# A change to a kernel

A Trainium2 kernel in raw Bass. Each change is traced through the code before it is run; then its result is given, and at the end why.

## The inputs

From the reference program:

~~~python
D_MODEL = 1024
BATCH = 1
SEQ = 256
DEPTH = 2
N_A = DEPTH // 2
N_B = DEPTH - N_A
N_DENSE = (DEPTH + 1) // 2
N_MOE = DEPTH // 2
HEAD_DIM = 128
N_HEADS_A = D_MODEL // HEAD_DIM
N_KV_HEADS_A = 2
GROUP_A = N_HEADS_A // N_KV_HEADS_A
N_IDX_HEADS = 8
IDX_DIM = 64
MAX_TOPK = 256
N_HEADS_B = D_MODEL // HEAD_DIM
ROPE_THETA = 500000.0
ROT_FRAC = 4
Q_BLOCK = 128
NORM_EPS = 1e-6
D_FF = 2816
N_EXPERTS = 8
TOP_K_EXPERTS = 2
A_Q = N_HEADS_A * HEAD_DIM
A_K = N_KV_HEADS_A * HEAD_DIM
A_V = N_KV_HEADS_A * HEAD_DIM
A_QI = N_IDX_HEADS * IDX_DIM
A_KI = IDX_DIM
A_WI = N_IDX_HEADS
A_IN = A_Q + A_K + A_V + A_QI + A_KI + A_WI
A_SPLITS = (A_Q, A_Q + A_K, A_Q + A_K + A_V, A_Q + A_K + A_V + A_QI, A_Q + A_K + A_V + A_QI + A_KI)
KV_B = 2 * N_HEADS_B * HEAD_DIM
kernel_name = "yoco_dsa_stickbreaking_moe_block"
_drawn_inputs = setup_inputs
def setup_inputs(seed: int = 0) -> dict:
    key = jax.random.key(seed)
    ks = iter(jax.random.split(key, 32))
    def w(shape, fan_in):
        return jax.random.normal(next(ks), shape, jnp.float32) * (fan_in ** -0.5)
    def gain(shape):
        return 1.0 + 0.02 * jax.random.normal(next(ks), shape, jnp.float32)
    return {
        "x": jax.random.normal(next(ks), (BATCH, SEQ, D_MODEL), jnp.float32),
        "a_norm_w": gain((N_A, D_MODEL)),
        "a_w_in": w((N_A, D_MODEL, A_IN), D_MODEL),
        "a_q_norm_w": gain((N_A, HEAD_DIM)),
        "a_k_norm_w": gain((N_A, HEAD_DIM)),
        "a_w_out": w((N_A, A_Q, D_MODEL), A_Q),
        "kv_norm_w": gain((D_MODEL,)),
        "kv_w": w((D_MODEL, KV_B), D_MODEL),
        "b_norm_w": gain((N_B, D_MODEL)),
        "b_w_q": w((N_B, D_MODEL, N_HEADS_B * HEAD_DIM), D_MODEL),
        "b_w_out": w((N_B, N_HEADS_B * HEAD_DIM, D_MODEL), N_HEADS_B * HEAD_DIM),
        "ffn_norm_w": gain((DEPTH, D_MODEL)),
        "dense_w_gate_up": w((N_DENSE, D_MODEL, 2 * D_FF), D_MODEL),
        "dense_w_down": w((N_DENSE, D_FF, D_MODEL), D_FF),
        "moe_router_w": w((N_MOE, D_MODEL, N_EXPERTS), D_MODEL),
        "moe_w_gate_up": w((N_MOE, N_EXPERTS, D_MODEL, 2 * D_FF), D_MODEL),
        "moe_w_down": w((N_MOE, N_EXPERTS, D_FF, D_MODEL), D_FF),
    }
def setup_inputs(seed=0):
    import zlib
    import numpy as np
    out = dict(_drawn_inputs(seed))
    spreads = {}
    factors = {'a_q_norm_w': 3.475, 'a_k_norm_w': 3.697, 'kv_norm_w': 2.736, 'b_norm_w': 3.362}
    for name, (base, spread) in spreads.items():
        noise = np.random.default_rng([zlib.crc32(name.encode()), seed]).standard_normal(out[name].shape)
        drawn = base * np.exp(spread * noise) if base else spread * noise
        out[name] = __import__('jax').numpy.asarray(drawn.astype(out[name].dtype))
    for name, factor in factors.items():
        out[name] = (out[name] * factor).astype(out[name].dtype)
    return out
~~~

## The kernel

This version passes the check below. Parts that the changes do not touch are left out, as marked.

~~~python
import concourse.bass as bass
from concourse import mybir
from concourse.alu_op_type import AluOpType as ALU
from contextlib import ExitStack
P = 128
TOK = 256
NT = TOK // P
DM = 1024
KD = DM // P
HD = 128
NH = 8
NKV = 2
GROUP = NH // NKV
IH, ID = 8, 64
# ... lines 15 to 17 left out
F = 2816
FSTEP = 256
STEPS = F // FSTEP
NEXP = 8
SLOTS = 96
CHUNKS = -(-TOK // SLOTS)
JOBS = NEXP * CHUNKS
RING = 4
# ... lines 26 to 32 left out
K_ID, K_BEFORE, K_UPTO, K_ONES, K_IMASK, K_SLOT, K_COS, K_SIN = 0, 128, 256, 384, 512, 768, 864, 896
K_EPS, K_ROW, K_TOKEN = 928, 929, 945
K_HD_EPS = 947
K_END = 948
NORM_A, NORM_F0, NORM_F1, NORM_KV, NORM_B = range(5)
# ... lines 38 to 46 stand in the diff
            b_w_q, b_w_out, ffn_norm_w, dense_w_gate_up, dense_w_down, moe_router_w,
            moe_w_gate_up, moe_w_down, consts, out):
    f32, f32r, i32 = mybir.dt.float32, mybir.dt.float32r, mybir.dt.int32
    ACT = mybir.ActivationFunctionType
    AX = mybir.AxisListType
    ctx = ExitStack()
    with ctx:
        def sb(name, shape, dt=f32):
# ... lines 55 to 67 stand in the diff
        uT_in = dn_more[:, 0, :].rearrange("p (k t) -> p k t", k=KD)
        dn_hi = sb("dn_hi", [P, 2, DM], f32r)
        dn_lo = sb("dn_lo", [P, 2, DM], f32r)
        cst = sb("cst", [P, K_END])
        h = sb("h", [P, NT, DM])
        u = sb("u", [P, NT, DM])
        with nc.sbuf_tensor("e_mem", [P, 4096], f32) as e_mem:
# ... lines 75 to 96 left out
        gate_of = sb("gate_of", [P, NT, JOBS + 1])
# ... lines 98 to 102 left out
        x_rows = nc.dram_tensor("x_rows", (JOBS * SLOTS, DM), f32, kind="Internal").ap()
        y_rows = nc.dram_tensor("y_rows", (JOBS * SLOTS, DM), f32, kind="Internal").ap()
        ident, before, upto = cst[:, K_ID:K_ID + P], cst[:, K_BEFORE:K_BEFORE + P], cst[:, K_UPTO:K_UPTO + P]
        ones, imask = cst[:, K_ONES:K_ONES + P], cst[:, K_IMASK:K_IMASK + 2 * P]
# ... lines 107 to 144 left out
        sp = [two_heads(v) for v in (work[:, 0:768], work[:, 768:1536], work[:, 1536:2304], take(768))]
# ... lines 146 to 150 left out
        rs_diag = work[:, 2048:2304]
        d_raw = work[:, 1024:2048].rearrange("p (b f c) -> p b f c", b=2, f=2)
        def d_parts(i):
# ... lines 154 to 160 stand in the diff
        h_T = q_T
        route_T = work[0:NEXP, 0:TOK]
# ... lines 163 to 175 stand in the diff
        bank = [pair[i // 2][:, 512 * (i % 2):512 * (i % 2) + 512] for i in range(8)]
        ident_in, consts_in, rows_in, qkw_in, router_in = (sem(n) for n in
            ("ident_in", "consts_in", "rows_in", "qkw_in", "router_in"))
# ... lines 179 to 182 left out
        up_in = [sem(f"up_in{s}") for s in range(RING)]
        dn_in = [sem(f"dn_in{s}") for s in range(RING)]
        up_h, up_l, up_used = sem("up_h"), sem("up_l"), sem("up_used")
        dn_h, dn_l, dn_used = sem("dn_h"), sem("dn_l"), sem("dn_used")
# ... lines 187 to 200 left out
        o_ps, o_h, o_l = sem("o_ps"), sem("o_h"), sem("o_l")
# ... lines 202 to 209 left out
        routeT_ps, routeT_act, routeT_dve, total_ps = sem("routeT_ps"), sem("routeT_act"), sem("routeT_dve"), sem("total_ps")
        route_ps, route_top, route_exp, sel_done = sem("route_ps"), sem("route_top"), sem("route_exp"), sem("sel_done")
        rank_ps, jobs_known = sem("rank_ps"), sem("jobs_known")
        first_gather, first_u_act, first_u_dve = sem("first_gather"), sem("first_u_act"), sem("first_u_dve")
# ... lines 214 to 220 stand in the diff
        e_scatter, e_added, out_done = sem("e_scatter"), sem("e_added"), sem("out_done")
        y_out, y_saved, tick_done, tick_last = sem("y_out"), sem("y_saved"), sem("tick_done"), sem("tick_last")
        y_zero, y_cleared = sem("y_zero"), sem("y_cleared")
        y_in_first = [sem(f"y_in_first{t}") for t in range(NT)]
        y_in_second = [sem(f"y_in_second{t}") for t in range(NT)]
        row_step = sem("row_step")
        u_ready, x_cleared, x_out, m_x_in, x_free = (sem(n) for n in ("u_ready", "x_cleared", "x_out", "m_x_in", "x_free"))
        block = ctx.enter_context(nc.Block())
        def up_tile(n, cols=512):
            return up_ring[:, n % RING, 0:KD * cols].rearrange("p (k c) -> p k c", k=KD)
# ... lines 231 to 246 stand in the diff
            return dn_ring[:, s, :].rearrange("p (b n) -> p b n", b=2)
        def expert_dn_slot(m):
            return m % E_DN_RING
        def dn_ring_slot(m):
            return (STEPS + expert_dn_slot(m) - 2) % RING
# ... lines 252 to 262 left out
        def up_arrived(n):
            return 16 * sum(2 if T_DENSE <= m < T_DENSE + STEPS or m in (T_IN + 2, T_IN + 4) else 1 for m in range(n % RING, n + 1, RING))
# ... lines 265 to 274 stand in the diff
            return k * (16 * uses.count(expert_dn_slot(m))) + (before + 16 * uses[:m + 1].count(expert_dn_slot(m)))
        def tile_done(i, k):
            return k * E_UP + (2 * T_MOE + i + 1)
        def job_free(m, k):
# ... lines 279 to 288 stand in the diff
        def hidden_cols(g):
            return E_COLS[g] // 4
        def job_piece(first, i, p, k):
            return k * (2 * STEPS) + (2 * (first + i) + p)
        def buffer(ring, n, cols):
            return ring[:, n % 2, 0:cols]
        def raw_piece(n, cols=512):
            tile, part = tile_part(n)
# ... lines 297 to 303 left out
        def _(sp):
            for t in range(NT):
                sp.dma_start(h[:, t, :], x[0, P * t:P * t + P, :]).then_inc(x_in[t], 16)
            def columns(n, w, *blocks):
                if n >= RING:
                    sp.wait_ge(*((up_used, 2 * (n - RING + 1)) if n - RING < T_OUT else (up_l, split_end(n - RING))))
                src = w.rearrange("(k p) c -> p k c", p=P)
                cols, at = sum(size for _, size in blocks), 0
                for c0, size in blocks:
                    sp.dma_start(up_tile(n, cols)[:, :, at:at + size], src[:, :, c0:c0 + size]).then_inc(up_in[n % RING], 16)
# ... lines 314 to 318 left out
            sp.dma_start(cst[:, P:K_END], consts[:, P:K_END]).then_inc(consts_in, 16)
            for j in IN_TILES:
                columns(T_IN + j, a_w_in[0], *IN_TILES[j])
                if j == 2:
                    sp.dma_start(qk_w[:, 0, :], a_q_norm_w[0].partition_broadcast(P)).then_inc(qkw_in, 16)
                    sp.dma_start(qk_w[:, 1, :], a_k_norm_w[0].partition_broadcast(P)).then_inc(qkw_in, 16)
                    sp.dma_start(router[:, :, :], moe_router_w[0].rearrange("(k p) e -> p k e", p=P)).then_inc(router_in, 16)
# ... lines 326 to 329 left out
            for i in range(STEPS + DN_LATE):
                if i < STEPS:
                    n = T_DENSE + i
                    sp.wait_ge(*((up_used, 2 * (n - RING + 1)) if n - RING < T_OUT else (up_l, split_end(n - RING))))
                    for g in range(2):
                        sp.dma_start(ffn_up(n % RING)[:, :, g, :], dup[:, :, g, FSTEP * i:FSTEP * (i + 1)])\
                          .then_inc(up_in[n % RING], 16)
                m = i - DN_LATE
                if m == 0:
                    sp.wait_ge(o_ps, 2)
                if m >= RING:
                    sp.wait_ge(dn_l, 2 * (m - RING + 1))
                if m >= 0:
                    sp.dma_start(ffn_dn(m % RING), ddn[:, 2 * m:2 * m + 2, :]).then_inc(dn_in[m % RING], 16)
            for first, w, c0 in ((T_BQ, b_w_q[0], 0), (T_BK, kv_w, 0), (T_BV, kv_w, DM), (T_BO, b_w_out[0], 0)):
                for j in range(2):
                    columns(first + j, w, (c0 + 512 * j, 512))
# ... lines 347 to 358 stand in the diff
            sp.wait_ge(dn_used, 2 * STEPS)
            expert_dn(0, 0)
# ... lines 361 to 389 stand in the diff
            sp.wait_ge(jobs_known, 1)
            last_job = sp.value_load(n_last_job[0:1, 0:1], min_val=NEXP - 1, max_val=JOBS - 1)
            with sp.If(last_job > NEXP - 1):
# ... lines 393 to 397 left out
            for half in range(2):
                for t in range(NT):
                    c = slice(512 * half, 512 * half + 512)
                    sp.wait_ge(e_added, NT * half + t + 1)
                    sp.dma_start(out[0, P * t:P * t + P, c], h[:, t, c]).then_inc(out_done, 16)
            sp.wait_ge(out_done, 16 * 2 * NT)
        @block.tensor
        def _(pe):
# ... lines 406 to 444 left out
            pe.transpose(bank[0][:, 0:5 * KD], norm_rows[:, :], ident[0:5 * KD, 0:5 * KD]).then_inc(nw_ps, 1)
# ... lines 446 to 466 left out
            def project(j, t, ks=range(KD)):
                cols = sum(size for _, size in IN_TILES[j])
# ... lines 469 to 486 left out
            def index_scores(t, heads, first_bank):
                keys = P * (t + 1)
                for n, i in enumerate(heads):
                    part = slice(ID * (i % 2), ID * (i % 2) + ID)
# ... lines 491 to 494 left out
            def heads_T(n, ps):
                src = k_raw if n == 0 else q_heads(n - 1)
# ... lines 497 to 500 left out
            def logits(g):
# ... lines 502 to 507 left out
                for b in range(n // per_bank):
                    part = ps[:, keys * per_bank * b:keys * per_bank * (b + 1)].rearrange("p (i s) -> p i s", i=per_bank)
# ... lines 510 to 662 left out
            def sticks_kept(j):
                pe.wait_ge(sp_done, j + 1)
                for i in range(2):
                    ps, src = bank[2 * (j % 3) + i], sp[j][:, i, :]
# ... lines 667 to 725 left out
            for n in range(2 * T_BO, 2 * T_BO + 4):
# ... lines 727 to 739 left out
                mm.then_inc(up_used, 1)
# ... lines 741 to 752 left out
            pe.wait_ge(sel_done, 1)
            routed = rt[:, 5]
# ... lines 755 to 762 stand in the diff
                for k in range(KD):
                    c = SLOTS * (k % 2)
                    for t in range(NT):
                        mm = pe.matmul(bank[gather_bank[k // 2]][:, c:c + SLOTS], h[:, t, P * k:P * k + P], m_pick[:, t, :],
                                       start=(t == 0), stop=(t == NT - 1))
                    if k % 2 == 1:
                        mm.then_inc(first_gather if k < KD - 1 else e_gather, 1)
            def on_third(out, a, w, place, start, stop):
                return pe.matmul(out, a, w, start=start, stop=stop, tile_position=(0, THIRD * place), skip_group_check=True)
            def part_of(v, place):
# ... lines 773 to 808 stand in the diff
                w = expert_dn_tile(i).rearrange("p (b n) -> p b n", b=2)
                thirds = [[hidden_third(i, f, n) for n in range(3)] for f in range(2)]
# ... lines 811 to 826 stand in the diff
                        right(f).then_inc(dn_used, 1)
                else:
                    left(0)
                    left(1).then_inc(dn_used, 1)
# ... lines 831 to 858 stand in the diff
                iteration(0, i)
            for k in range(NEXP - 1):
                job(k)
            pe.wait_ge(jobs_known, 1)
            last_job = pe.value_load(n_last_job[0:1, 0:1], min_val=NEXP - 1, max_val=JOBS - 1)
# ... lines 864 to 872 left out
        def _(act):
            act.dma_start(cst[:, 0:P], consts[:, 0:P]).then_inc(ident_in, 16)
            for r, w in ((NORM_A, a_norm_w), (NORM_F0, ffn_norm_w), (NORM_KV, kv_norm_w.unsqueeze(0)), (NORM_B, b_norm_w)):
                n = KD * w.shape[0]
                act.dma_start(norm_rows[KD * r:KD * r + n, :], w.rearrange("l (k c) -> (l k) c", c=P)).then_inc(rows_in, 16)
            def copy(out_, in_, scale=1.0):
                return act.activation(out_, in_, ACT.Copy, scale=scale)
            def up_piece(n, unsplit=0):
                tile, part = tile_part(n)
                if part == 0:
                    act.wait_ge(up_in[tile % RING], up_arrived(tile))
                if n >= 2 * T_IN + 6:
                    act.wait_ge(up_used, n - 3 if n in (2 * T_OUT, 2 * T_OUT + 1) else n - 1)
                copy(buffer(up_hi, n, 2048), raw_piece(n)).then_inc(up_h, 1 + unsplit)
            def dn_piece(n):
                if n % 2 == 0:
                    act.wait_ge(dn_in[(n // 2) % RING], dn_arrived(n // 2))
                if n >= 2:
                    act.wait_ge(dn_used, n - 1)
                copy(buffer(dn_hi, n, DM), ffn_dn((n // 2) % RING)[:, n % 2, :]).then_inc(dn_h, 1)
# ... lines 893 to 935 left out
            def proj_copy(j, t):
                act.wait_ge(*((proj_ps, j - 1) if j < 4 and t == 0 else (up_used, 2 * j + t + 1)))
                cols = sum(size for _, size in IN_TILES[j])
# ... lines 939 to 954 left out
            def relu_scores(n):
                act.wait_ge(idx_qk, n + 1)
                for odd in range(2):
                    ps = bank[(4, 6, 4)[n] + odd]
                    if n == 0:
                        dst, src = rel0[:, odd:8:2, :], ps.rearrange("p (i s) -> p i s", i=4)
                    else:
                        dst, src = rel1[:, 4 * (n - 1) + odd:4 * n:2, :], ps.rearrange("p (i s) -> p i s", i=2)
# ... lines 963 to 1083 left out
            def log1p(j):
                act.wait_ge(z_exp, j + 1)
                act.activation(sp[j], sp[j], ACT.Ln, bias=1.0).then_inc(z_log, 1)
            def stick_weights(j):
                act.wait_ge(kept_ps, j + 1)
                act.activation(att[:, 2 * j:2 * j + 2, :], both_banks(pair[j % 3]), ACT.Exp).then_inc(stick_done, 1)
            def values_copy(half):
                for t in range(NT):
                    if t == 0:
                        act.wait_ge(v_ps, half + 1)
                    else:
                        act.wait_ge(up_used, 2 * (T_BV + half + 1))
                    copy(v_b[:, t, 512 * half:512 * half + 512], bank[6 + t], rs[:, 2, t:t + 1]).then_inc(v_sb, 1)
# ... lines 1097 to 1116 left out
            def stream_T(half):
                act.wait_ge(hT_ps, 2 * half + 1)
                copy(h_T[:, 4 * half:4 * half + 4, 0:P], bank[4 + 2 * half].rearrange("p (j c) -> p j c", j=4)).then_inc(hT_act, 1)
# ... lines 1120 to 1124 left out
            copy(route_T[:, 0:P], bank[0][0:NEXP, 0:P]).then_inc(routeT_act, 1)
# ... lines 1126 to 1137 left out
            e.then_inc(route_exp, 1)
            def gathered(k):
                act.wait_ge(e_u, k + 1)
# ... lines 1141 to 1168 stand in the diff
                    iteration(k, i, last)
            silu_step(0, 0, first=True)
            with act.Fori(0, NEXP - 1) as k:
                job(k)
            act.wait_ge(jobs_known, 1)
            last_job = act.value_load(n_last_job[0:1, 0:1], min_val=NEXP - 1, max_val=JOBS - 1)
# ... lines 1175 to 1179 left out
        def _(pool):
            pool.wait_ge(ident_in, 16)
            pool.tensor_copy(ident_r, ident).then_inc(tables_set, 1)
            pool.wait_ge(consts_in, 16)
            pool.wait_ge(qkw_in, 32)
            for j, (angle, first) in enumerate(((cos, 0), (sin, 16), (cos, 16), (sin, 0))):
                pool.tensor_tensor(q_table[:, j], angle, qk_w[:, 0:1, first:first + 16].to_broadcast([P, NT, 16]), ALU.mult)
            pool.tensor_tensor(qk_w[:, 1, 32:HD], qk_w[:, 1, 32:HD], qk_w[:, 0, 32:HD], ALU.mult).then_inc(tables_set, 1)
# ... lines 1188 to 1200 stand in the diff
            pool.tensor_scalar(not_strict, upto, STRICT_BOUND, None, ALU.mult).then_inc(stick_consts, 1)
            steps = [0]
            def then_next(ins):
# ... lines 1204 to 1211 left out
            def fetch(j):
                for place in range(4):
                    part = slice(THIRD * place, THIRD * place + THIRD)
                    src = x_rows[bass.ds(j * SLOTS, SLOTS), 256 * place:256 * place + 256]
                    pool.dma_start(m_x[part, :].rearrange("t (n c) -> t n c", n=3),
                                   src.rearrange("(n t) c -> t n c", n=3)).then_inc(m_x_in, 16)
            pool.wait_ge(jobs_known, 1)
            rank, routed, gate, misc = rt[:, 3], rt[:, 5], rt[:, 7], rt[:, 9]
# ... lines 1220 to 1229 left out
            then_next(pool.tensor_tensor(gate1, gate, spare, ALU.mult))
            then_next(pool.tensor_tensor(gate2, gate, second, ALU.mult))
            first_row, second_row = (folded(v) for v in (first_row, second_row))
# ... lines 1233 to 1239 stand in the diff
                        .then_inc(x_out, 16)
            gate1, gate2 = (folded(v) for v in (gate1, gate2))
            then_next(pool.tensor_scalar(spare[:, 0, 0:1], misc[:, 0, 6:7], float(SLOTS), float((NEXP - 1) * SLOTS) - NO_SLOT,
# ... lines 1243 to 1251 left out
            def save(k):
                pool.wait_ge(y_saved, k + 1)
                pool.wait_ge(x_free, k + 1)
                pool.tensor_tensor(tick, tick, tick, ALU.mult).then_inc(tick_done, 1)
                fetch(k + 1)
                pool.wait_ge(e_y_act, k + 2)
                pool.wait_ge(e_y_dve, k + 2)
                pool.dma_start(y_rows[bass.ds(k * SLOTS, SLOTS), :], m_y).then_inc(y_out, 16)
# ... lines 1260 to 1264 left out
            last_job = pool.value_load(n_last_job[0:1, 0:1], min_val=NEXP - 1, max_val=JOBS - 1)
            with pool.If(last_job > NEXP - 1):
# ... lines 1267 to 1278 stand in the diff
                pool.indirect_dma_start(y_second[:, t, :], None, y_rows, bass.IndirectOffsetOnAxis(rows_i[:, 1, t:t + 1], 0))\
                    .then_inc(y_in_second[t], 16)
        @block.vector
        def _(dve):
# ... lines 1283 to 1300 left out
            def widen(n):
# ... lines 1302 to 1304 left out
                dve.tensor_copy(rs_wide[:, n - 1, :], bank[(6, 7)[n - 1]][:, 0:TOK]).then_inc(wide_done, 1)
# ... lines 1306 to 1309 left out
            def dn_piece(n):
                dve.wait_ge(dn_h, n + 1)
                dve.tensor_tensor(buffer(dn_lo, n, DM), ffn_dn((n // 2) % RING)[:, n % 2, :],
                                  buffer(dn_hi, n, DM).bitcast(f32), ALU.subtract).then_inc(dn_l, 1)
# ... lines 1314 to 1322 left out
            def output_part(n, ps):
                for part in range(2):
                    dve.wait_ge(o_h, 2 * n + part + 1)
# ... lines 1326 to 1491 left out
            for i in range(STEPS):
# ... lines 1493 to 1499 left out
                dve.wait_ge(up_used, 2 * (T_DENSE + i + 1))
# ... lines 1501 to 1514 left out
            for half in range(2):
                for t in range(NT):
# ... lines 1517 to 1519 left out
                    else:
                        dve.wait_ge(dn_used, 2 * STEPS)
# ... lines 1522 to 1529 left out
            def scaled_heads(dst, ps, factor=1):
                return dve.tensor_tensor(dst, ps[:, :].rearrange("p (i t) -> p i t", i=4),
                                         rs_wide[:, factor:factor + 1, :].to_broadcast([P, 4, TOK]), ALU.mult)
# ... lines 1533 to 1539 stand in the diff
            up_piece(n + 4)
            uT_half(3, 2, 1, NORM_KV)
            dve.wait_ge(up_used, 2 * (T_BQ + 2))
            scaled_heads(q_T[:, 4:8, :], pair[bq_pair[1]]).then_inc(bq_sb, 1)
            up_piece(n + 5)
            up_piece(n + 6)
            dve.wait_ge(up_used, 2 * (T_BK + 1))
            scaled_heads(kT_b[:, 0:4, :], pair[bk_pair[0]], 0).then_inc(bk_sb, 1)
            up_piece(n + 7)
            up_piece(n + 8)
            dve.wait_ge(up_used, 2 * (T_BK + 2))
            scaled_heads(kT_b[:, 4:8, :], pair[bk_pair[1]], 0).then_inc(bk_sb, 1)
# ... lines 1552 to 1554 left out
            def softplus(j):
                dve.wait_ge(z_log, j + 1)
                dve.scalar_tensor_tensor(sp[j], both_banks(pair[j % 3]), 0.0, sp[j], ALU.max, ALU.add).then_inc(sp_done, 1)
# ... lines 1558 to 1574 left out
            dve.memset(slot_of[:, :, JOBS:JOBS + 1], NO_SLOT).then_inc(e_y_act, 1)
            dve.memset(gate_of[:, :, 0:1], 0.0).then_inc(e_y_dve, 1)
# ... lines 1577 to 1579 left out
            lg, gt, eq, rank, fits, routed, ex, gate = (rt[:, j] for j in range(8))
            misc = rt[:, 9]
            wide = [P, NT, NEXP]
            dve.wait_ge(routeT_ps, 2)
            dve.tensor_copy(route_T[:, P:TOK], bank[2][0:NEXP, 0:P]).then_inc(routeT_dve, 1)
# ... lines 1585 to 1589 left out
            first, second = top8[:, :, 0:1], top8[:, :, 1:2]
# ... lines 1591 to 1598 left out
            dve.tensor_tensor(routed, fits, gt, ALU.add).then_inc(sel_done, 1)
# ... lines 1600 to 1607 left out
            def pick(j):
                for t in range(NT):
                    last = dve.tensor_scalar(m_pick[:, t, :], slot_no, slot_of[:, t, bass.ds(j, 1)], None, ALU.is_equal)
                last.then_inc(e_pick, 1)
# ... lines 1612 to 1617 left out
            last.then_inc(e_pick, 1)
            def first_slots(b):
                dve.wait_ge(*((first_gather, b + 1) if b < 3 else (e_gather, 1)))
                for k in (2 * b, 2 * b + 1):
                    c = slice(SLOTS * k, SLOTS * k + SLOTS)
                    e = dve.tensor_scalar(m_u_now[:, c], bank[gather_bank[b]][:, SLOTS * (k % 2):SLOTS * (k % 2) + SLOTS],
                                          nw[:, KD * NORM_F1 + k:KD * NORM_F1 + k + 1], None, ALU.mult)
# ... lines 1625 to 1631 stand in the diff
            first_slots(3)
            def gathered(k):
                dve.wait_ge(m_x_in, 64 * k)
                dve.transpose(m_xT.rearrange("p (b t) -> p b t", t=THIRD), m_x.rearrange("p (b c) -> p b c", c=THIRD))\
                   .then_inc(x_free, 1)
                dve.wait_ge(x_free, k + 1)
                dve.wait_ge(e_u_now, k)
                w = nw[:, KD * NORM_F1:KD * (NORM_F1 + 1)].unsqueeze(1).unsqueeze(3).to_broadcast([P, 3, KD, THIRD])
                dve.tensor_tensor(m_u.rearrange("p (k n t) -> p n k t", n=3, t=THIRD),
                                  m_xT.rearrange("p (n k t) -> p n k t", n=3, t=THIRD), w, ALU.mult).then_inc(e_u, 1)
            def add_saved(rows_in, rows, which, t):
                dve.wait_ge(rows_in[t], 16)
                reads(mark(dve.scalar_tensor_tensor(h[:, t, :], rows[:, t, :], rows_f[:, which, t, 0:1], h[:, t, :], ALU.mult, ALU.add)))
            def add_scattered(k, half):
# ... lines 1646 to 1681 stand in the diff
            def late_routing():
                for t in range(NT):
                    dve.tensor_scalar(u[:, t, :].rearrange("p (q k c) -> p k q c", q=4, c=THIRD),
                                      h[:, t, :].rearrange("p (k q c) -> p k q c", q=4, c=THIRD),
                                      rs[:, 3, t:t + 1], None, ALU.mult).then_inc(u_ready, 1)
                dve.wait_ge(first_u_dve, 2)
# ... lines 1688 to 1691 left out
                last.then_inc(x_free, 1)
                dve.tensor_scalar(n_last_job[:, :], misc[:, 0, 6:7], float(NEXP - 1), None, ALU.add).then_inc(e_u, 1)
# ... lines 1694 to 1705 left out
            last_job = dve.value_load(n_last_job[0:1, 0:1], min_val=NEXP - 1, max_val=JOBS - 1)
# ... lines 1707 to 1746 left out
~~~

## The check

Each version is built for the chip and then run in the instruction-level simulator with its race detector on. The run must end, and the outputs must be finite and agree with the reference within bounds. A version can fail by a data race, a semaphore race, a deadlock, NaN or inf, wrong values, a read of memory that it has not written, or a refusal by the build. The simulator fills memory that was never written with NaN and refuses most reads of bytes that still belong to an earlier tile.

## Change 1, to the kernel above

~~~diff
--- before.py
+++ after.py
@@ -38,9 +38,12 @@
 T_IN, T_OUT, T_DENSE = 0, 5, 7
 T_BQ, T_BK, T_BV, T_BO = T_DENSE + STEPS, T_DENSE + STEPS + 2, T_DENSE + STEPS + 4, T_DENSE + STEPS + 6
 T_MOE = T_BO + 2
-E_COLS = (1024, 1024, 768)
+E_COLS = (1536, 1280)
 GROUPS = len(E_COLS)
-E_UP = 4 * GROUPS
+E_UP = 8 * GROUPS
+E_RING = 8
+E_SLOTS = (3, 4, 0, 1, 2, 5, 6, 7)
+X_PARTS = STEPS
 I_COLS, I_HALF = 584, 292
 IN_TILES = {2: ((0, 256), (C_K, 256)), 3: ((256, 512),), 4: ((768, 256), (C_V, 256))}
 def program(nc, x, a_norm_w, a_w_in, a_q_norm_w, a_k_norm_w, a_w_out, kv_norm_w, kv_w, b_norm_w,
@@ -55,13 +58,11 @@
             return ctx.enter_context(nc.sbuf_tensor(name, shape, dt))
         def sem(name):
             return ctx.enter_context(nc.semaphore(name))
+        dn_ring = sb("dn_ring", [P, RING, 2048])
+        with nc.sbuf_tensor("e_ring", [P, E_RING, 3072], f32) as e_ring:
+            pass
         up_ring = sb("up_ring", [P, RING, 4096])
-        dn_ring = sb("dn_ring", [P, RING, 2048])
-        with nc.sbuf_tensor("up_more0", [P, 4096], f32) as up_more0:
-            pass
         up_hi = sb("up_hi", [P, 2, 2048], f32r)
-        with nc.sbuf_tensor("up_more1", [P, 4096], f32) as up_more1:
-            pass
         up_lo = sb("up_lo", [P, 2, 2048], f32r)
         with nc.sbuf_tensor("dn_more", [P, 2, 2048], f32) as dn_more:
             pass
@@ -154,7 +155,7 @@
             if i == STEPS - 1:
                 return uT_hi[:, 0:2, :], uT_lo[:, 0:2, :]
             return (v[:, :].rearrange("p (f c) -> p f c", f=2) for v in (hid_hi, hid_lo))
-        m_hid = e_mem[:, 0:768]
+        m_hid = e_mem[:, 0:1152]
         m_pick = work[:, 1536:1536 + NT * SLOTS].rearrange("p (t c) -> p t c", t=NT)
         m_pickT = work[0:SLOTS, 1792:1792 + TOK]
         q_flat = q_T[:, :, :].rearrange("p h t -> p (h t)")
@@ -163,13 +164,15 @@
         m_y = q_flat[0:SLOTS, 0:DM]
         m_u = q_flat[:, DM:DM + KD * SLOTS]
         m_u_now = work[:, 768:768 + KD * SLOTS]
-        m_hT = e_mem[:, 768:768 + GROUPS * 768].rearrange("p (g c) -> p g c", g=GROUPS)
+        m_hT = e_mem[:, 1152:1152 + GROUPS * 1152].rearrange("p (g c) -> p g c", g=GROUPS)
         y_first = u
         m_x = u[:, 0, 0:768]
-        m_xT = e_mem[:, 768 + GROUPS * 768:2 * 768 + GROUPS * 768]
-        y_second = up_ring[:, T_MOE % RING, 0:NT * DM].rearrange("p (t c) -> p t c", t=NT)
+        m_xT = u[:, 1, 0:768]
+        y_second = e_ring[:, E_SLOTS[0], 0:NT * DM].rearrange("p (t c) -> p t c", t=NT)
+        with nc.psum_tensor("e_ps", [P, 8, 512], f32) as e_ps:
+            pass
         pair = [ctx.enter_context(nc.psum_tensor(f"pair{i}", [P, 1024], f32)) for i in range(4)]
-        gate_ps, up_ps = pair[0], pair[3]
+        gate_ps, up_ps = e_ps[:, 0:3, :], e_ps[:, 5:8, :]
         uT_bank = ((4, 5, 6, 7), (0, 1, 6, 7), (2, 3, 4, 5))
         bq_pair, bk_pair = (0, 3), (1, 2)
         gather_bank = (4, 5, 7, 3)
@@ -214,7 +217,7 @@
         e_silu, e_raw, e_hT = sem("e_silu"), sem("e_raw"), sem("e_hT")
         e_y_act, e_y_dve = sem("e_y_act"), sem("e_y_dve")
         e_pick, e_pickT, e_pickT_sb = sem("e_pick"), sem("e_pickT"), sem("e_pickT_sb")
-        e_up_in = [sem(f"e_up_in{n}") for n in range(2)]
+        e_up_in = [sem(f"e_up_in{n}") for n in range(E_RING)]
         e_dn_in = [sem(f"e_dn_in{n}") for n in range(2)]
         e_gather, e_u, e_u_now = sem("e_gather"), sem("e_u"), sem("e_u_now")
         e_y_left = sem("e_y_left")
@@ -231,16 +234,12 @@
         def index_tile(half):
             return up_ring[:, half, 0:4 * I_COLS].rearrange("p (k c) -> p k c", k=4)
         def expert_slot(i):
-            return i % E_UP % E_RING
-        def expert_tile(i):
-            s = expert_slot(i)
-            return up_ring[:, (T_MOE + s) % RING, :] if s < RING else (up_more0, up_more1)[s - RING][:, :]
+            return E_SLOTS[i % E_RING]
         def expert_cols(i):
-            cols = E_COLS[i % E_UP // 4]
-            return expert_tile(i)[:, 0:4 * cols].rearrange("p (k c) -> p k c", k=4)
+            cols = E_COLS[i % E_UP // 8]
+            return e_ring[:, expert_slot(i), 0:2 * cols].rearrange("p (k c) -> p k c", k=2)
         def expert_in(i):
-            s = expert_slot(i)
-            return up_in[(T_MOE + s) % RING] if s < RING else e_up_in[s - RING]
+            return e_up_in[expert_slot(i)]
         def ffn_up(s):
             return up_ring[:, s, :].rearrange("p (k g c) -> p k g c", k=KD, g=2)
         def ffn_dn(s):
@@ -265,10 +264,7 @@
         def dn_arrived(n):
             return 16 * (n // RING + 1)
         def job_up_arrived(i, k):
-            s = expert_slot(i)
-            ahead = up_arrived(max(n for n in range(T_MOE) if n % RING == (T_MOE + s) % RING)) if s < RING else 0
-            uses = [expert_slot(j) for j in range(E_UP)]
-            return k * (32 * uses.count(s)) + (ahead + 32 * uses[:i + 1].count(s))
+            return k * (16 * E_UP // E_RING) + 16 * (i // E_RING + 1)
         def job_dn_arrived(m, k):
             before = dn_arrived(max(n for n in range(STEPS) if n % RING == dn_ring_slot(m))) if expert_dn_slot(m) >= 2 else 0
             uses = [expert_dn_slot(j) for j in range(STEPS)]
@@ -279,10 +275,9 @@
             last_user = m - E_DN_RING if m >= E_DN_RING else max(range(m, STEPS, E_DN_RING)) - STEPS
             return k * (2 * STEPS) + 2 * (STEPS + last_user + 1)
         E_DN_RING = RING + 2
-        E_RING = RING + 2
-        FIRST = 3
+        FIRST = 7
         DN_LATE = 2
-        E_DN_LATE = 4
+        DN_STEP = (8, 9, 10, 12, 13, 15, 16, 18, 19, 21, 22)
         THIRD = SLOTS // 3
         def group_done(g, k):
             return k * GROUPS + (g + 1)
@@ -347,12 +342,9 @@
             eup = moe_w_gate_up[0].rearrange("e (k p) (g c) -> e p k g c", p=P, g=2)
             edn = moe_w_down[0].rearrange("e (m p b) n -> e p m (b n)", p=P, b=2)
             def expert_up(i, e):
-                g, c0 = i // 4, sum(E_COLS[:i // 4])
-                for part in range(2):
-                    k = 4 * (i % 2) + 2 * part
-                    src = eup[bass.ds(e, 1), :, k:k + 2, i % 4 // 2, c0:c0 + E_COLS[g]]
-                    sp.dma_start(expert_cols(i)[:, 2 * part:2 * part + 2, :], src.rearrange("e p k c -> (e p) k c"))\
-                      .then_inc(expert_in(i), 16)
+                g, k, c0 = i // 8, 2 * (i % 4), sum(E_COLS[:i // 8])
+                src = eup[bass.ds(e, 1), :, k:k + 2, i % 8 // 4, c0:c0 + E_COLS[g]]
+                sp.dma_start(expert_cols(i), src.rearrange("e p k c -> (e p) k c")).then_inc(expert_in(i), 16)
             def expert_dn(m, e):
                 src = edn[bass.ds(e, 1), :, m, :]
                 sp.dma_start(expert_dn_tile(m), src.rearrange("e p c -> (e p) c")).then_inc(expert_dn_in(m), 16)
@@ -361,29 +353,26 @@
             expert_dn(1, 0)
             for i in range(RING):
                 sp.wait_ge(up_l, split_end(T_MOE + i - RING))
-                if i == RING - 1:
-                    sp.wait_ge(o_ps, 4)
-                    sp.wait_ge(dn_l, 2 * STEPS)
-                    expert_dn(2, 0)
-                    expert_dn(3, 0)
                 expert_up(i, 0)
-            expert_dn(4, 0)
-            expert_dn(5, 0)
+            expert_up(RING, 0)
+            sp.wait_ge(o_ps, 4)
+            sp.wait_ge(dn_l, 2 * STEPS)
+            for m in range(2, E_DN_RING):
+                expert_dn(m, 0)
             sp.wait_ge(up_used, 2 * T_MOE)
-            for i in range(RING, E_RING):
+            for i in range(RING + 1, E_RING):
                 expert_up(i, 0)
             def job(k, e, next_e, first=False, last=False):
-                for i in range(E_RING, E_UP + E_RING):
+                for step in range(E_UP):
+                    i = step + E_RING
                     if i < E_UP or not last:
-                        sp.wait_ge(up_used, tile_done(i - E_RING, k))
+                        sp.wait_ge(up_used, tile_done(step, k))
                         expert_up(i % E_UP, e if i < E_UP else next_e)
-                    m = i - E_DN_LATE
-                    if m < STEPS and not (first and m < E_DN_RING):
-                        sp.wait_ge(dn_used, job_free(m, k))
-                        expert_dn(m, e)
-                    if STEPS <= m < STEPS + 2 and not last:
-                        sp.wait_ge(dn_used, job_free(m - STEPS, k + 1))
-                        expert_dn(m - STEPS, next_e)
+                    for m in range(STEPS):
+                        loaded_at = 7 if m == 5 else DN_STEP[m - 6] if m > 5 else DN_STEP[m + 6] - E_UP
+                        if step == loaded_at and not (first and m < E_DN_RING):
+                            sp.wait_ge(dn_used, job_free(m, k))
+                            expert_dn(m, e)
             job(0, 0, 1, first=True)
             with sp.Fori(1, NEXP - 1) as k:
                 job(k, k, k + 1)
@@ -755,8 +744,8 @@
             pe.matmul(bank[6][:, 0:8], before, routed[:, 0, :], start=True, stop=True)
             pe.matmul(bank[6][:, 8:16], ones, routed[:, 0, :], start=True, stop=False)
             pe.matmul(bank[6][:, 8:16], before, routed[:, 1, :], start=False, stop=True).then_inc(rank_ps, 1)
-            pe.matmul(bank[2][:, 16:24], ones, routed[:, 0, :], start=True, stop=False)
-            pe.matmul(bank[2][:, 16:24], ones, routed[:, 1, :], start=False, stop=True).then_inc(total_ps, 1)
+            pe.matmul(bank[4][:, 384:392], ones, routed[:, 0, :], start=True, stop=False)
+            pe.matmul(bank[4][:, 384:392], ones, routed[:, 1, :], start=False, stop=True).then_inc(total_ps, 1)
             keep_clock(1)
             def gather_first():
                 pe.wait_ge(e_pick, 1)
@@ -773,36 +762,35 @@
                 return v[THIRD * place:THIRD * place + THIRD, :]
             def expert_up(k, i):
                 job, tile = k + i // E_UP, i % E_UP
-                g = tile // 4
+                g = tile // 8
                 pe.wait_ge(expert_in(i), job_up_arrived(tile, job))
-                if i < 2:
-                    pe.wait_ge((first_u_act, e_u_now)[i], 1)
-                    pe.wait_ge(first_u_dve, i + 1)
+                if i < 4:
+                    pe.wait_ge(*((first_u_act, 1), (first_u_dve, 1), (e_u_now, 1), (first_u_dve, 2))[i])
                 elif tile == 0:
                     pe.wait_ge(e_u_now, job + 1)
-                if tile % 4 == 0 and i > 0:
+                if tile % 8 == 0 and i > 0:
                     pe.wait_ge(e_silu, group_done(g - 1, job))
-                if tile % 4 == 2 and i > 2:
+                if tile % 8 == 4 and i > 4:
                     pe.wait_ge(e_raw, group_done(g - 1, job))
-                ps, cols = (gate_ps, up_ps)[tile % 4 // 2], hidden_cols(g)
+                ps, cols = (gate_ps, up_ps)[tile % 8 // 4], hidden_cols(g)
                 w = expert_cols(i).rearrange("p k (m c) -> p k m c", c=256)
-                for j in range(4):
-                    k_row = 4 * (tile % 2) + j
+                for j in range(2):
+                    k_row = 2 * (tile % 4) + j
                     for n in range(3):
                         rows = m_u_now[:, SLOTS * k_row + THIRD * n:SLOTS * k_row + THIRD * n + THIRD]
                         for place in range(4):
-                            out = part_of(ps, place)[:, 256 * n:256 * n + cols].rearrange("p (m c) -> p m c", c=64)
+                            out = ps[THIRD * place:THIRD * place + THIRD, n, 0:cols].rearrange("p (m c) -> p m c", c=64)
                             mm = on_third(out, rows, w[:, j, :, 64 * place:64 * place + 64], place,
-                                          k_row == 0 and n != 1, k_row == KD - 1)
+                                          k_row == 0, k_row == KD - 1)
                 mm.then_inc(up_used, 1)
             def hidden_third(m, f, n):
-                g = m // 4
-                block = 2 * (n * (hidden_cols(g) // 64) + m % 4) + f
+                g = m // 6
+                block = 2 * (n * (hidden_cols(g) // 64) + m % 6) + f
                 return m_hT[:, g, THIRD * block:THIRD * block + THIRD]
             def expert_dn(k, i):
                 pe.wait_ge(expert_dn_in(i), job_dn_arrived(i, k))
-                if i % 4 == 0:
-                    pe.wait_ge(e_hT, group_done(i // 4, k))
+                if i % 6 == 0:
+                    pe.wait_ge(e_hT, group_done(i // 6, k))
                 if i == 0:
                     pe.wait_ge(e_y_act, k + 1)
                     pe.wait_ge(e_y_dve, k + 1)
@@ -811,16 +799,16 @@
                 def left(f):
                     start, stop = i == 0 and f == 0, i == STEPS - 1 and f == 1
                     for n in range(3):
-                        on_third(part_of(bank[2], n), thirds[f][n], w[:, f, 0:512], n, start, stop)
+                        on_third(part_of(bank[3], n), thirds[f][n], w[:, f, 0:512], n, start, stop)
                     for n in range(2):
-                        mm = on_third(part_of(bank[2], 3)[:, 256 * n:256 * n + 256], thirds[f][n], w[:, f, 768:1024], 3,
+                        mm = on_third(part_of(bank[3], 3)[:, 256 * n:256 * n + 256], thirds[f][n], w[:, f, 768:1024], 3,
                                       start and n == 0, stop)
                     return mm
                 def right(f):
                     start, stop = i == 0 and f == 0, i == STEPS - 1 and f == 1
                     for n in range(3):
-                        on_third(part_of(bank[3], n)[:, 0:256], thirds[f][n], w[:, f, 512:768], n, start, stop)
-                    return on_third(part_of(bank[3], 3)[:, 0:256], thirds[f][2], w[:, f, 768:1024], 3, start, stop)
+                        on_third(part_of(bank[4], n)[:, 0:256], thirds[f][n], w[:, f, 512:768], n, start, stop)
+                    return on_third(part_of(bank[4], 3)[:, 0:256], thirds[f][2], w[:, f, 768:1024], 3, start, stop)
                 if i < STEPS - 1:
                     for f in range(2):
                         left(f)
@@ -831,28 +819,29 @@
                     right(0)
                     right(1).then_inc(dn_used, 1)
             def iteration(k, i, last=False):
+                if i == 8 and last:
+                    pe.wait_ge(e_pick, 2)
+                    for t in range(NT):
+                        mm = pe.transpose(bank[4][0:SLOTS, 256 + P * t:256 + P * t + P], m_pick[:, t, :], ident)
+                    mm.then_inc(e_pickT, 1)
                 if i < E_UP or not last:
                     expert_up(k, i)
-                if i == 6 and last:
-                    pe.wait_ge(e_pick, 2)
-                    for t in range(NT):
-                        mm = pe.transpose(bank[5][0:SLOTS, P * t:P * t + P], m_pick[:, t, :], ident)
-                    mm.then_inc(e_pickT, 1)
-                if 0 <= i - E_DN_LATE < STEPS:
-                    expert_dn(k, i - E_DN_LATE)
+                if i == 8 and last:
+                    pe.wait_ge(e_pickT_sb, 1)
+                if i in DN_STEP:
+                    expert_dn(k, DN_STEP.index(i))
             def job(k, last=False):
                 for i in range(FIRST, E_UP + FIRST):
                     iteration(k, i, last)
             def scatter_last(k):
-                pe.wait_ge(e_pickT_sb, 1)
                 pe.wait_ge(e_y_left, k + 1)
                 for t in range(NT):
-                    pe.matmul((pair[2], pair[0])[t][:, 0:512], m_pickT[:, P * t:P * t + P], m_y[:, 0:512], start=True, stop=True)\
+                    pe.matmul((pair[3], pair[0])[t][:, 0:512], m_pickT[:, P * t:P * t + P], m_y[:, 0:512], start=True, stop=True)\
                       .then_inc(e_scatter, 1)
                 pe.wait_ge(e_y_act, k + 2)
                 pe.wait_ge(e_y_dve, k + 2)
                 for t in range(NT):
-                    pe.matmul((pair[2], pair[0])[t][:, 512:1024], m_pickT[:, P * t:P * t + P], m_y[:, 512:1024], start=True, stop=True)\
+                    pe.matmul((pair[3], pair[0])[t][:, 512:1024], m_pickT[:, P * t:P * t + P], m_y[:, 512:1024], start=True, stop=True)\
                       .then_inc(e_scatter, 1)
             gather_first()
             for i in range(FIRST):
@@ -1141,28 +1130,27 @@
                 act.wait_ge(up_used, tile_done(-1, k))
                 copy(m_u_now, m_u).then_inc(e_u_now, 1)
             def silu_step(k, g, first=False):
-                act.wait_ge(up_used, tile_done(4 * g + 1, k))
+                act.wait_ge(up_used, tile_done(8 * g + 3, k))
                 if not first:
                     act.wait_ge(e_hT, group_done(g - 1, k))
                 cols = hidden_cols(g)
-                act.activation(m_hid[:, 0:3 * cols].rearrange("p (n c) -> p n c", n=3),
-                               gate_ps[:, 0:768].rearrange("p (n c) -> p n c", n=3)[:, :, 0:cols], ACT.Silu).then_inc(e_silu, 1)
+                act.activation(m_hid[:, 0:3 * cols].rearrange("p (n c) -> p n c", n=3), gate_ps[:, :, 0:cols], ACT.Silu).then_inc(e_silu, 1)
             def result(k):
                 act.wait_ge(dn_used, job_piece(STEPS, STEPS - 1, 1, k))
                 act.wait_ge(y_saved, k + 1)
-                copy(m_y[:, 0:512], bank[2][0:SLOTS, :]).then_inc(e_y_left, 1)
-                copy(m_y[0:32, 768:1024], bank[2][96:128, 0:256])
-                copy(m_y[32:64, 768:1024], bank[2][96:128, 256:512]).then_inc(e_y_act, 1)
+                copy(m_y[:, 0:512], bank[3][0:SLOTS, :]).then_inc(e_y_left, 1)
+                copy(m_y[0:32, 768:1024], bank[3][96:128, 0:256])
+                copy(m_y[32:64, 768:1024], bank[3][96:128, 256:512]).then_inc(e_y_act, 1)
             def iteration(k, i, last=False):
+                if i == 8 and last:
+                    act.wait_ge(e_pickT, 1)
+                    copy(m_pickT, bank[4][0:SLOTS, 256:256 + TOK]).then_inc(e_pickT_sb, 1)
                 if i == E_UP and not last:
                     gathered(k + 1)
-                if i % 4 == 1 and (i < E_UP or not last):
-                    silu_step(k + i // E_UP, i % E_UP // 4)
-                if i == STEPS - 1 + E_DN_LATE:
+                if i % 8 == 3 and (i < E_UP or not last):
+                    silu_step(k + i // E_UP, i % E_UP // 8)
+                if i == DN_STEP[-1]:
                     result(k)
-                if i == 7 and last:
-                    act.wait_ge(e_pickT, 1)
-                    copy(m_pickT, bank[5][0:SLOTS, 0:TOK]).then_inc(e_pickT_sb, 1)
             def job(k, last=False):
                 act.activation(one_out[:, :], ones[0:1, 0:1], ACT.Silu)
                 for i in range(FIRST, E_UP + FIRST):
@@ -1188,13 +1176,13 @@
             pool.wait_ge(logits_ps, 6)
             pool.memset(m_y, 0.0).then_inc(y_zero, 1)
             pool.wait_ge(y_zero, 1)
-            pool.wait_ge(up_used, 2 * (T_DENSE + 3))
             def clear(rows, first, end, done):
                 pool.dma_start(rows[first * SLOTS:end * SLOTS, :].rearrange("(j s) c -> s j c", s=SLOTS),
                                m_y.unsqueeze(1).to_broadcast([SLOTS, end - first, DM])).then_inc(done, 16)
             clear(y_rows, NEXP - 1, JOBS, y_cleared)
-            clear(x_rows, 1, 12, x_cleared)
-            clear(x_rows, 12, JOBS, x_cleared)
+            for part in range(X_PARTS):
+                pool.wait_ge(up_used, 2 * (T_DENSE + part))
+                clear(x_rows, 1 + (JOBS - 1) * part // X_PARTS, 1 + (JOBS - 1) * (part + 1) // X_PARTS, x_cleared)
             pool.wait_ge(dn_used, 2 * STEPS)
             pool.memset(minus_ones, -1.0)
             pool.tensor_copy(ident_r, ident).then_inc(stick_consts, 1)
@@ -1233,7 +1221,7 @@
             then_next(pool.tensor_scalar(rows_x[:, 0, :].unsqueeze(2), first_row, NO_SLOT, None, ALU.add))
             then_next(pool.tensor_scalar(rows_x[:, 1, :].unsqueeze(2), second_row, NO_SLOT, None, ALU.add))
             pool.wait_ge(u_ready, NT)
-            pool.wait_ge(x_cleared, 32)
+            pool.wait_ge(x_cleared, 16 * X_PARTS)
             for which in range(2):
                 for t in range(NT):
                     pool.indirect_dma_start(x_rows, bass.IndirectOffsetOnAxis(rows_x[:, which, t:t + 1], 0), u[:, t, :], None)\
@@ -1267,12 +1255,12 @@
                 with pool.Fori(NEXP - 1, JOBS - 1) as k:
                     save(k)
             pool.wait_ge(y_saved, last_job + 1)
-            pool.wait_ge(x_free, last_job + 1)
+            pool.wait_ge(e_u, last_job + 1)
             pool.tensor_tensor(tick, tick, tick, ALU.mult).then_inc(tick_last, 1)
             for t in range(NT):
                 pool.indirect_dma_start(y_first[:, t, :], None, y_rows, bass.IndirectOffsetOnAxis(rows_i[:, 0, t:t + 1], 0))\
                     .then_inc(y_in_first[t], 16)
-            pool.wait_ge(up_used, tile_done(E_RING, last_job))
+            pool.wait_ge(up_used, tile_done(8, last_job))
             pool.wait_ge(tick_last, 1)
             pool.tensor_tensor(tick, tick, tick, ALU.mult)
             for t in range(NT):
@@ -1533,7 +1521,7 @@
             widen(2)
             dve.wait_ge(wide_done, 2)
             dve.wait_ge(y_cleared, 16)
-            dve.wait_ge(x_cleared, 32)
+            dve.wait_ge(x_cleared, 16 * X_PARTS)
             scaled_heads(q_T[:, 0:4, :], pair[bq_pair[0]]).then_inc(bq_sb, 1)
             up_piece(n + 3)
             uT_half(3, 2, 0, NORM_KV)
@@ -1625,7 +1613,7 @@
                 e.then_inc(first_u_dve, 1)
             first_slots(1)
             dve.wait_ge(total_ps, 1)
-            dve.tensor_reduce(misc[:, 0, 5:6], bank[2][:, 2 * NEXP:3 * NEXP], AX.X, ALU.max)
+            dve.tensor_reduce(misc[:, 0, 5:6], bank[4][:, 384:384 + NEXP], AX.X, ALU.max)
             for t in range(NT):
                 last = dve.tensor_scalar(misc[:, t, 2:3], first[:, t, :], rs[:, 3, t:t + 1], -1.0, ALU.mult, ALU.mult)
             last.then_inc(route_top, 1)
@@ -1646,36 +1634,36 @@
                 for t in range(NT):
                     c = slice(512 * half, 512 * half + 512)
                     dve.wait_ge(e_scatter, NT * half + t + 1)
-                    dve.scalar_tensor_tensor(h[:, t, c], (pair[2], pair[0])[t][:, c], gate_of[:, t, bass.ds(k + 1, 1)], h[:, t, c],
+                    dve.scalar_tensor_tensor(h[:, t, c], (pair[3], pair[0])[t][:, c], gate_of[:, t, bass.ds(k + 1, 1)], h[:, t, c],
                                              ALU.mult, ALU.add).then_inc(e_added, 1)
             def hidden_step(k, g):
                 cols = hidden_cols(g)
                 dve.wait_ge(e_silu, group_done(g, k))
-                dve.wait_ge(up_used, tile_done(4 * g + 3, k))
+                dve.wait_ge(up_used, tile_done(8 * g + 7, k))
                 v = m_hid[:, 0:3 * cols].rearrange("p (n c) -> p n c", n=3)
-                dve.tensor_tensor(v, v, up_ps[:, 0:768].rearrange("p (n c) -> p n c", n=3)[:, :, 0:cols], ALU.mult).then_inc(e_raw, 1)
+                dve.tensor_tensor(v, v, up_ps[:, :, 0:cols], ALU.mult).then_inc(e_raw, 1)
                 dve.wait_ge(e_raw, group_done(g, k))
                 dve.transpose(m_hT[:, g, 0:3 * cols].rearrange("p (m b t) -> p m b t", b=2, t=THIRD),
                               m_hid[:, 0:3 * cols].rearrange("p (m c b) -> p m b c", b=2, c=THIRD)).then_inc(e_hT, 1)
             def result(k):
                 dve.wait_ge(dn_used, job_piece(STEPS, STEPS, 0, k))
                 dve.wait_ge(y_saved, k + 1)
-                dve.tensor_copy(m_y[:, 512:768], bank[3][0:SLOTS, 0:256])
-                dve.tensor_copy(m_y[64:96, 768:1024], bank[3][96:128, 0:256]).then_inc(e_y_dve, 1)
+                dve.tensor_copy(m_y[:, 512:768], bank[4][0:SLOTS, 0:256])
+                dve.tensor_copy(m_y[64:96, 768:1024], bank[4][96:128, 0:256]).then_inc(e_y_dve, 1)
             def iteration(k, i, last=False):
-                if i % 4 == 3 and i < E_UP:
-                    hidden_step(k, i // 4)
-                if i == STEPS - 1 + E_DN_LATE:
-                    result(k)
-                if i == 3 and last:
+                if i == FIRST and last:
                     dve.wait_ge(e_gather, 1)
                     pick(k)
+                if i % 8 == 7 and i < E_UP:
+                    hidden_step(k, i // 8)
+                if i == DN_STEP[-1]:
+                    result(k)
                 if i == 9 and not last:
                     gathered(k + 1)
-                if last and i in (7, 8):
-                    add_saved(y_in_first, y_first, 4, i - 7)
                 if last and i in (9, 10):
-                    add_saved(y_in_second, y_second, 5, i - 9)
+                    add_saved(y_in_first, y_first, 4, i - 9)
+                if last and i in (12, 13):
+                    add_saved(y_in_second, y_second, 5, i - 12)
             def job(k, last=False):
                 for i in range(FIRST, E_UP + FIRST):
                     iteration(k, i, last)
~~~

### Trace

1. Hunks in order. Constants: `STEPS` 11, `T_MOE` 26, `GROUPS` 2, `E_UP` 16.
- `E_COLS` becomes (1536, 1280); `E_RING` 8, `E_SLOTS`, `X_PARTS` 11.
- `e_ring` [P,8,3072] lies over `up_ring`, `up_hi`, `up_lo`.
- `m_hid` 1152, `m_hT` 2×1152, `m_xT` into `u[:,1]`, `y_second` into slot 3.
- `e_ps`: gate in banks 0-2, up in banks 5-7.
- Eight `e_up_in`; new slot and arrival functions; `FIRST` 7, `DN_STEP`.
- SP: one DMA per up tile, reordered preamble, new job schedule.
- PE: totals move from bank 2 to bank 4; down results to banks 3, 4; pick transpose to bank 4; scatter to `pair[3]`, `pair[0]`.
- ACT and DVE steps re-indexed; the DVE reduce reads bank 4.
- Pool: eleven clears, `e_u` and `tile_done(8)` waits.

2. SBUF aliasing. `e_ring` is 8×3072×4 = 98304 bytes, equal to 65536+16384+16384, so nothing grows. Tiles 22, 23, 24, 25 sit in ring slots 2, 3, 0, 1.
- i=0, slot 3, elements 9216-12288: ring slot 2, waits for tile 22.
- i=1, slot 4, 12288-15360: ring slot 3, tile 23.
- i=2, slot 0: ring slot 0, tile 24.
- i=3, slot 1, 3072-6144: ring slots 0 and 1, tile 25.
- i=4, slot 2, 6144-9216: ring slots 1 and 2, both already waited for.
- Slots 5-7 reach `up_hi`/`up_lo` and follow `sp.wait_ge(up_used, 2 * T_MOE)`.

Each load follows the release of its bytes. `e_mem` use ends at 3456 of 4096.

3. Up counts. Each slot takes two DMAs per job, so `job_up_arrived` is 32k+16 for tiles 0-7 and 32k+32 for tiles 8-15. SP step s waits for `tile_done(s,k)` = 16k+53+s and refills that same slot with tile s+8. One transfer is in flight per semaphore. The source chunk `2*(i%4)` and half `i%8//4` match `k_row` and `ps` on PE.

4. Down schedule. `loaded_at` for m=0..10 is 0, 2, 3, 5, 6, 7, 8, 9, 10, 12, 13. For m=0, `job_free` = 22k+14, the previous job's piece 6, which PE runs at i=16 right after this job's tile 0. For m=6 the load at step 8 waits for piece 0, run at i=8 and loaded at step 0. For m=10 the load at step 13 waits for piece 4 at i=13. Can SP block a load PE needs earlier? Every awaited piece was loaded at an earlier step, so no cycle forms. i=22 lies inside `range(7, 23)`.

5. Up matmuls. Each third n now has its own bank and each place its own quadrant. The output is 384 or 320 columns, within 512. `start` at `k_row == 0` opens exactly one group per bank × quadrant. Tile 8 waits for `e_silu` 2k+1, tile 12 for `e_raw` 2k+1, and the next job's tiles 0 and 4 for 2k+2. Silu runs at i=11 and 19, `hidden_step` at 7 and 15; `expert_dn` waits for `e_hT` at pieces 0 and 6. Block index `2*(6n+m%6)+f` peaks at 35, columns 1120-1152. Group 1 peaks at 29, ending at 960 = 3×320. The indices agree.

6. Totals in bank 4. `gather_bank = (4, 5, 7, 3)`, so bank 4 also holds gathered chunks 0 and 1 in columns 0-192. Does PE's gather collide with `dve.tensor_reduce(misc[:, 0, 5:6], bank[4][:, 384:384 + NEXP], ...)`? The reduce follows `first_slots(1)`, which waits for `first_gather` 2, raised by a later matmul than those into bank 4. The gather's `start` clears bits and leaves columns 384-392 intact. That pair is ordered.

7. Who evacuates chunks 0 and 1? DVE's printed calls are `first_slots(1)` and `first_slots(3)`, and `first_u_dve` is counted only to 2. PE's tile 0, which uses `k_row` 0 and 1, waits on `(first_u_act, 1)`. ScalarE therefore reads bank 4, columns 0-192, once the gather has filled it. ACT's own lines for this are left out. On DVE, the printed path is `wait_ge(first_gather, 2)`, two `tensor_scalar`, `wait_ge(total_ps, 1)`, then the reduce. None of these comes from ACT. The Trainium skill, "PSUM — Partial Sum Buffer", states that ScalarE and VectorE on one bank × quadrant collide even read against read and at disjoint columns. Both reads span all 128 partitions. In the earlier version the totals sat in bank 2, which is not a gather bank. The printed lines leave the two reads of bank 4 unordered, and both are released within the same gather.

8. Last-job pick. The transposes write bank 4, columns 256-512, after `e_pick` 2. DVE issues `pick(k)` at i=7, behind the previous `result`, which read bank 4; the same skill page gives VectorE a strict FIFO queue, and the increment rides on the later instruction. ACT copies after `e_pickT`. PE waits for `e_pickT_sb` before piece 0 writes bank 4, and that wait also replaces the one removed from `scatter_last`. The chain holds.

9. Results and scatter. ACT reads bank 3 at `dn_used` 22k+43, after `left(1)`; DVE reads bank 4 at 22k+44. The engines use separate banks. The scatter writes banks 6, 0, 7, 1 with `start=True`, after `e_y_left`, which follows the last silu and `e_hT`.

10. `m_xT` in `u[:,1,0:768]`. The transpose writes it after `m_x_in` 64k, so after a `fetch`. The wait between the row scatter out of `u` and the first fetch is in lines left out. `y_first` overwrites `u` after `e_u` ≥ last_job+1: `late_routing` gives 1 and `gathered(k)` brings k+1, which covers the last read of `m_xT`. `y_second` fills 2048 elements of slot 3, whose last user is tile 8, matching `tile_done(8, last_job)`.

11. Clears. Bounds `1 + 23*part//11` run 1, 3, 5, … 21, 24 without gaps. Eleven DMAs give 176 = `16 * X_PARTS` for both waiters. The gating waits on `up_used` end at 34, inside the dense phase, ahead of DVE's wait. The wait removed before the `y_rows` clear leaves `y_zero` guarding its source. The total semaphore count cannot be formed from the printed lines.

12. Weighing. Space, counts, schedule and indices close. The one open item is step 7: the reduce moved into the bank that ScalarE evacuates, with no ordering wait on DVE's printed path. It arises once, before the first expert tile, so nothing else is met earlier. It would close only if ACT's unprinted read stood behind a later DVE signal such as `route_top`. The forecast is a PSUM bank conflict on bank 4, reported as a data race.

Verdict before the run: it fails with a data race (chance of passing: 36 in 100).

### Result

The version failed with a data race.

~~~text
PsumBankConflict: PSUM bank conflict (core 0): DVE READ(pair2) and the earlier Activation READ(pair2) both use PSUM bank 4, partitions 0-31, and nothing orders them: the earlier instruction is Activation instruction #254 and engine DVE is only synchronized with Activation instructions through #252.
Prior Instruction I-10334 : ACT Activation out=[dt.float32@work_set+864:[[2304, 128], [1, 96]]] in=[dt.float32@pair2_set+96:[[1024, 128], [1, 96]], 0, dt.float32@nw_set+17:[[40, 128], [1, 1]], 0] func=ActivationFunctionType.Copy  update:S[first_u_act]++1
Current Instruction I-11402 : DVE TensorReduce wait:S[total_ps]>=1 out=[dt.float32@rt_set+149:[[160, 128], [1, 1]]] in=[dt.float32@pair2_set+384:[[1024, 128], [1, 8]]] op=AluOpType.max axis=AxisListType.X 
~~~

## Trying a fix

Step 7 names this fault: ScalarE's read of `pair2_set+96` (bank 4, gathered chunk 1) raises `first_u_act`, while DVE's `TensorReduce` at `pair2_set+384` waits only for `total_ps`. A DVE wait for `first_u_act` 1 orders both; bank 2 would meet the new `gate_ps`.

~~~diff
--- before.py
+++ after.py
@@ -1614,4 +1614,5 @@
             first_slots(1)
             dve.wait_ge(total_ps, 1)
+            dve.wait_ge(first_u_act, 1)
             dve.tensor_reduce(misc[:, 0, 5:6], bank[4][:, 384:384 + NEXP], AX.X, ALU.max)
             for t in range(NT):
~~~

The increment rides on the ScalarE read named in the message, so the reduce now starts after it, and no count or space changes. A deadlock would need ScalarE to wait, directly or through other engines, for a later DVE signal such as `route_top` before that read; the message lists the read as earlier than the reduce, which makes this unlikely. The larger risk is a second fault in the reworked expert schedule or in left-out lines that the first one hid. Chance of passing: 72 in 100.

The patched version passed the check.

The run confirms that the wait orders both reads of bank 4 and that no deadlock follows; the patched version was not run on a chip. The patch cures the fault and keeps every part of the change. It gives up one overlap: the reduce, and with it `route_top` behind it, now stands after ScalarE's evacuation of the gathered chunk. The forecast rested in part on ScalarE's left-out lines, and said so by weighing a deadlock.

## Why change 1 failed

The rule comes from the Trainium skill, "PSUM — Partial Sum Buffer": two engines must not use one bank × quadrant at once, even for two reads of disjoint columns. Before the change the reduce read bank 2, which is not in `gather_bank`. A chip would be harmed whenever the two reads overlap in time: that page reports status 1004 and mostly wrong read data. This was not run on a chip.

The trace in hindsight. Step 7 decided it. It inferred ScalarE's read of bank 4 from PE's wait `(first_u_act, 1)`, since ACT's own lines are left out; the message confirms that read. Step 12 left open whether ACT's read stood behind a later DVE signal such as `route_top`. It does not: the patched version makes `route_top` wait for that read and still ends. Step 10 (the wait before the first `fetch`) and step 11 (the semaphore total) also rested on left-out lines. The patched version keeps those places unchanged, so the simulator and the build accept them, which settles nothing about the chip. The trace named no second fault, and none showed.

To carry over. When a small PSUM result moves into free columns of another bank, list every engine that touches that bank on the same partition quadrants in the same phase, reads included, and find what orders each pair of accesses from different engines, directly or through a chain of waits. Where an engine's lines are not printed, the waits on the semaphores it raises can suggest which bank it evacuates, and the message can confirm it.
